# A change to a kernel

A Trainium2 kernel in raw Bass. Each change is traced through the code before it is run; then its result is given, and at the end why.

## The inputs

From the reference program:

~~~python
D_MODEL = 2048
BATCH = 1
SEQ = 256
DEPTH = 1
CHUNK = 64
LEFT_CHUNKS = 8
BAND = LEFT_CHUNKS + 1
MIX_WIDTH = D_MODEL
ATTN_WIDTH = MIX_WIDTH // 2
POOL_WIDTH = MIX_WIDTH - ATTN_WIDTH
HEAD_DIM = 128
N_HEADS = ATTN_WIDTH // HEAD_DIM
REL_CLIP = 128
POOL_WINDOWS = (2, 4, 8, 16)
N_POOL_GROUPS = len(POOL_WINDOWS)
POOL_GROUP = POOL_WIDTH // N_POOL_GROUPS
IN_WIDTH = 3 * ATTN_WIDTH + POOL_WIDTH
D_FF = 5632
CONV_WIDTH = 3
NORM_EPS = 1e-6
CTX_LEN = 256
GRID_W = 64
Q_BLOCK = 128
ROPE_THETA = 10000.0
EPS = 1e-6
ADA_CHUNKS = 6
A_HEADS = 16
A_KV_HEADS = 4
A_HEAD_DIM = 128
B_HEADS = 8
B_HEAD_DIM = 64
B_V_DIM = 2 * B_HEAD_DIM
A_Q = A_HEADS * A_HEAD_DIM
A_KV = A_KV_HEADS * A_HEAD_DIM
B_QK = B_HEADS * 2 * B_HEAD_DIM
B_V = B_HEADS * B_V_DIM
KV_WIDTH = 2 * A_KV + B_QK + B_V
IN_WIDTH_2 = KV_WIDTH + A_Q + B_QK + 2 * D_MODEL
D_FF_2 = -(-8 * D_MODEL // (3 * 256)) * 256
_drawn_inputs = setup_inputs
def setup_inputs(seed=0):
    out = dict(first_inputs(seed))
    for name, value in second_inputs(seed + 1).items():
        if name != "x":
            out[name + "_2"] = value
    return out
def setup_inputs(seed=0):
    import zlib
    import numpy as np
    out = dict(_drawn_inputs(seed))
    spreads = {}
    factors = {'pre_mix_g': 3.209,
     'rel_bias': 4.182,
     'pool_scale': 3.354,
     'post_mix_g': 3.404,
     'pre_ffn_g': 3.423,
     'conv_b': 6.772,
     'post_ffn_g': 4.788,
     'ctx_2': 3.079,
     'b_ada_2': 4.583,
     'norm1_g_2': 8.0,
     'q_norm_a_2': 8.0,
     'k_norm_a_2': 8.0,
     'q_norm_b_2': 8.0,
     'k_norm_b_2': 8.0,
     'lam_q1_2': 8.0,
     'lam_k1_2': 6.489,
     'lam_q2_2': 8.0,
     'lam_k2_2': 8.0,
     'subln_g_2': 29.412,
     'norm2_g_2': 6.624}
    for name, (base, spread) in spreads.items():
        noise = np.random.default_rng([zlib.crc32(name.encode()), seed]).standard_normal(out[name].shape)
        drawn = base * np.exp(spread * noise) if base else spread * noise
        out[name] = __import__('jax').numpy.asarray(drawn.astype(out[name].dtype))
    for name, factor in factors.items():
        out[name] = (out[name] * factor).astype(out[name].dtype)
    return out
~~~

## The kernel

This version passes the check below. Parts that the changes do not touch are left out, as marked.

~~~python
from contextlib import ExitStack
import math
import numpy as np
import concourse.bass as bass
from concourse import mybir
F32 = mybir.dt.float32
F32R = mybir.dt.float32r
ALU = mybir.AluOpType
ACT = mybir.ActivationFunctionType
AX = mybir.AxisListType
ds = bass.ds
P = 128
S = 256
D = 2048
KT = D // P
DFF = 5632
FT = DFF // P
UK = 4
GW = 256
RING = 4
HD = 128
H1 = 8
# ... lines 23 to 29 left out
COND_SLOTS = 4
COND_PARTS = 8
COND_N = D // 4
# ... lines 33 to 36 left out
VEC = {}
# ... lines 38 to 41 left out
    VEC[_name] = _at
    _at += _n
NVEC = _at
# ... lines 45 to 52 left out
        self.after = after
        self.bodies = groups // per_body
# ... lines 55 to 65 left out
        for i, at in enumerate(self.parts_at):
# ... lines 67 to 71 left out
A_STEPS = {"conv": (2, 1), "glu": (2, 1), "down1": 1, "q": 1, "mix_out": 2, "down2": 2, "out": 1}
# ... lines 73 to 80 left out
    for st in stages:
        st.ub, st.gb, st.vb, st.ab, st.ib = u, g, v, a, n
        st.vpb = sum(steps(V_STEPS, st.kind, i) for i in range(st.GB))
        st.apb = sum(steps(A_STEPS, st.kind, i) for i in range(st.GB))
# ... lines 85 to 89 left out
    for st, prior, after in zip(stages, [None] + stages[:-1], stages[1:] + [None]):
        st.prior, st.next = prior, after
    assert n == ADA_ITEMS
    return stages
def build(nc, xT, ctxT, vec, cvec, cst, rel, w_in, pool_w, w_o, w_up, w_down, w_ada, w_in2, w_bra, w_brb, w_out2,
# ... lines 95 to 108 left out
    st_inh = Stage("w_in_head", cols("w_in", 0, 0, GW), 2, 4, "scale", op=0, across=True)
    st_in = Stage("w_in", cols("w_in", 0, 2 * GW, GW), 14, 4, "scale", ada=1, tile0=4)
    st_o = Stage("w_o", cols("w_o", 0, 0, GW), 8, 4, "mix_out", ada=1, op=16)
# ... lines 112 to 133 left out
    with ExitStack() as ctx:
        place = {"at": 4224}
        def here(n_bytes):
            at = place["at"]
# ... lines 138 to 146 left out
        X = sb("x_res", [P, KT, S], F32, here(KT * S * 4))
        xc_at = here(KT * 4 * S * 4)
        XC = sb("operand", [P, KT, 2, 2, S], F32R, xc_at)
        XC32 = sb("operand_scratch", [P, KT, 2, 2, S], F32, xc_at)
        r_at = here(72 * S * 4)
        R = sb("tiles", [P, 72, S], F32, r_at)
# ... lines 153 to 157 left out
        CA = sb("cond_sums", [P, COND_PARTS], F32, here(COND_PARTS * 4))
        IO = sb("ident_ones", [P, 256], F32, here(1024))
        RS = sb("rstd", [P, S], F32, here(S * 4))
        V = sb("vectors", [P, NVEC], F32, here(NVEC * 4 + 28 & ~31))
        MOD = sb("mods", [P, 2 * ADA_ITEMS], F32, here(2 * ADA_ITEMS * 4))
        GS = sb("gain_scale", [P, KT], F32, here(KT * 4))
        SM = sb("small", [P, 40], F32, here(160))
# ... lines 165 to 174 stand in the diff
        gates = nc.dram_tensor("gates_spilled", (P, 32, S), F32).ap()
        PS = ctx.enter_context(nc.psum_tensor("acc", [P, 2, 2, 512], F32))
        TP = ctx.enter_context(nc.psum_tensor("turned", [P, 2, 512], F32))
        NB = ctx.enter_context(nc.psum_tensor("sums", [P, 512], F32))
        CT = ctx.enter_context(nc.psum_tensor("cond_silu_tail", [P, COND_N], F32))
        def sem(name):
            return ctx.enter_context(nc.semaphore(name))
        raw_in = [sem(f"raw_in{i}") for i in range(RING)]
        hi_done = sem("hi_done")
        lo_done = sem("lo_done")
        used = sem("used")
        evac_done = sem("evac_done")
        vstep = sem("vstep")
        astep = sem("astep")
        cond_in = [sem(f"cond_in{i}") for i in range(COND_SLOTS)]
        cond_used = sem("cond_used")
        mods_done = sem("mods_done")
        silu_done = sem("silu_done")
        in_x = [sem(f"in_x{c}") for c in range(4)]
        in_c = [sem(f"in_c{i}") for i in range(2)]
        in_gain, in_vec, in_ones, in_cst, in_att, in_ctx, in_rope = (sem(f"in_{n}") for n in ("gain", "vec", "ones", "cst", "att", "ctx", "rope"))
        sq_ready, acc_ready, sum_ready, root_ready, rstd_ready = (
            sem(n) for n in ("squares_ready", "acc_ready", "sum_ready", "root_ready", "rstd_ready"))
        cleared = sem("acc_cleared")
        op_hi = sem("operand_hi")
        opnd = sem("operand_ready")
        x_new = sem("residual_tile")
# ... lines 202 to 209 stand in the diff
        n_sq, n_sum, n_root, n_inv, n_scaled, n_t1, n_t2, n_rope, n_bcast, n_table, n_late = (
            sem(n) for n in ("n_sq", "n_sum", "n_root", "n_inv", "n_scaled", "n_t1", "n_t2", "n_rope",
                             "n_bcast", "n_table", "n_late"))
        k_swap = [sem(f"key_swapped{i}") for i in range(2)]
        q_swap = [sem(f"query_swapped{i}") for i in range(2)]
        gate_out = [sem(f"gate_out{i}") for i in range(2)]
        gate_a, gate_b = sem("gate_a"), sem("gate_b")
        a_scored, a_neg, a_exp, a_inv, a_prob, a_turned, a_copied, a_summed, a_out = (
            sem(n) for n in ("a_scored", "a_neg", "a_exp", "a_inv", "a_prob", "a_turned", "a_copied", "a_summed",
                             "a_out"))
        b_scored, b_neg, b_exp, b_inv, b_nl, b_p1, b_prob, b_turned, b_copied, b_summed, b_out = (
            sem(n) for n in ("b_scored", "b_neg", "b_exp", "b_inv", "b_nl", "b_p1", "b_prob", "b_turned", "b_copied",
                             "b_summed", "b_out"))
        a_max, b_max = sem("a_max"), sem("b_max")
        lam_exp, lam_sum, lam_vec = sem("lam_exp"), sem("lam_sum"), sem("lam_vec")
        o_sq, o_sum, o_root, o_inv, o_norm = (sem(n) for n in ("o_sq", "o_sum", "o_root", "o_inv", "o_norm"))
        split_hi = sem("split_hi")
        in_ga, in_gb = sem("in_gate_a"), sem("in_gate_b")
        out_stored = sem("out_stored")
# ... lines 229 to 234 left out
        def ast(st, b, gb, i):
            return b * st.apb + (st.ab + sum(steps(A_STEPS, st.kind, x) for x in range(gb)) + i + 1)
        def filled(st, b, j):
# ... lines 238 to 246 stand in the diff
            return st.gb + 2
        def evacuated(st):
            return st.gb + st.G + 2
        def used_all(st):
            return st.ub + st.upb * st.bodies + RING
        def rep(ap, *n):
            return bass.AP(ap.tensor, ap.offset, [ap.ap[0]] + [[0, x] for x in n] + [ap.ap[-1]])
# ... lines 254 to 257 left out
        CH = [(0, 0, 1), (4, 0, 1), (16, 1, 1), (20, 1, 1), (24, 1, 1), (28, 1, 1),
# ... lines 259 to 275 left out
        HR = XC32[:, 13, 1, 1, :]
# ... lines 277 to 311 left out
        def _(sp):
# ... lines 313 to 338 left out
            for n, (k0, k1) in enumerate(((0, 8), (8, 12), (12, 14), (14, KT))):
                sp.wait_ge(evac_done, groups_before(st_d2) + k1 // 2)
                sp.dma_start(out[:, k0:k1, :], X[:, k0:k1, :]).then_inc(out_stored, 16)
            sp.wait_ge(out_stored, 4 * 16)
        @block.gpsimd
# ... lines 344 to 356 stand in the diff
            count = 0
            def step(ins):
                nonlocal count
                count += 1
                ins.then_inc(poolstep, 1)
            for g, w in enumerate(WINDOWS):
                u_t = R[:, 24 + 2 * g:26 + 2 * g, :]
                src, d, turn = u_t, 1, 0
                while d < w:
                    dst = R[:, 52 + 2 * turn:54 + 2 * turn, :]
                    if count:
                        pool.wait_ge(poolstep, count)
# ... lines 369 to 371 left out
                pool.wait_ge(poolstep, count)
                fix = poolfix[:, 32 * g:32 * g + 32].rearrange("p (a t) -> p a t", a=2)[:, :, 0:w - 1]
                step(pool.tensor_tensor(src[:, :, 0:w - 1], src[:, :, 0:w - 1], fix, ALU.mult))
                pool.wait_ge(poolstep, count)
# ... lines 376 to 421 left out
        def _(act):
# ... lines 423 to 426 left out
            def post(st, b, gb):
# ... lines 428 to 435 left out
                elif st.kind in SUMMED:
# ... lines 437 to 446 left out
                    if gain is not None:
                        if st.kind == "down2":
                            act.wait_ge(astep, ast(st, b, gb, 0))
                        for m in range(2):
                            y = R[:, ds(tile + Yt + m, 1), :].rearrange("p a n -> p (a n)")
                            ins = act.activation(y, PS[:, gb % 2, m, 0:S] if st.kind == "mix_out" else y, ACT.Copy,
                                                 scale=V[:, ds(tile + VEC[gain] + m, 1)])
# ... lines 454 to 465 left out
            def newest_tap(st, b, gb):
# ... lines 467 to 471 left out
                for m in range(2):
                    ins = act.activation(Cb[:, m, :], Zp[:, m, 2:S + 2], ACT.Identity, scale=V[:, ds(t2 + m, 1)],
                                         bias=V[:, ds(tb + m, 1)])
                ins.then_inc(astep, 1)
            def body(st, b, final=False, norm=None, then={}):
                for j in range(RING, RING + st.upb):
                    closing = final and st.kind in SUMMED and j - RING == st.last[-1]
                    if closing:
                        post(st, b, st.GB - 1)
                    if j < st.upb or not final:
                        hi(st, b, j)
                    elif st.next is not None:
                        hi(st.next, 0, j - st.upb)
                    if st is st_dn1 and j == RING + 6:
                        act.wait_ge(mod_v, b + 1)
                        act.activation(XC[:, ds(4 * b, 4), 0, 1, :], XC32[:, ds(4 * b, 4), 1, 1, :],
                                       ACT.Copy).then_inc(mod_hi, 1)
                    if st is st_ba and j == RING + 1:
                        for t in GA_AT[2 * b:2 * b + 2]:
                            stored = R[:, t:t + 2, :]
                            act.activation(stored, stored, ACT.Sigmoid).then_inc(gate_a, 1)
                    if st is st_ba and j == RING + 3:
                        if b == 0:
                            act.wait_ge(in_gb, 16)
                            act.wait_ge(evac_done, evacuated(st_g))
                        kept = R[:, 16 + 4 * b:20 + 4 * b, :]
                        act.activation(kept, kept, ACT.Sigmoid).then_inc(gate_b, 1)
                    if st is st_ba and j == RING + 5:
                        act.wait_ge(o_norm, b + 1)
                        act.activation(XC[:, 2 * b:2 * b + 2, 0, 0, :], R[:, 2 * b + 40:2 * b + 42, :],
                                       ACT.Copy).then_inc(split_hi, 1)
                    if st.kind == "glu" and j - RING == st.last[0] + 1:
                        gate_act(st, b)
                    at = j - RING
                    if at in then:
                        then[at]()
                    if norm is not None and at == 5:
                        root(norm)
                    if st.kind == "conv":
                        if st.across and at == st.last[1]:
                            post(st, b, 0)
                        if at in st.last:
                            newest_tap(st, b, st.last.index(at))
                        elif at - 2 == st.last[0]:
                            post(st, b, 0)
                    elif at in st.last and st.kind in LOW_FIRST:
                        low_half(st, b, st.last.index(at))
                    elif at in st.last and not closing:
                        post(st, b, st.last.index(at))
            def run(st):
                alone = not joined(st)
                if st.kind in ("conv", "glu"):
                    for b in range(st.bodies - alone):
                        body(st, b)
                else:
                    with act.Fori(0, st.bodies - alone) as b:
                        body(st, b)
                if alone:
                    body(st, st.bodies - 1, final=True)
            def root(i, n=D):
                act.wait_ge(sum_ready, i + 1)
                act.activation(RS[:], NB[:, 0:S], ACT.Sqrt, bias=SM[:, EPS_C:EPS_C + 1],
                               scale=1.0 / n).then_inc(root_ready, 1)
# ... lines 535 to 544 left out
            for c in range(4):
                act.wait_ge(in_x[c], 16)
                for kt in range(4 * c, 4 * c + 4):
                    act.activation(XC[:, kt, 0, 0, :], X[:, kt, :], ACT.Copy,
                                   scale=V[:, VEC["pre_mix"] + kt:VEC["pre_mix"] + kt + 1]).then_inc(op_hi, 1)
# ... lines 550 to 552 left out
                if c == 0:
                    act.dma_start(V[:, n_gain:NVEC], vec[:, n_gain:NVEC]).then_inc(in_vec, 16)
                    act.dma_start(IO[:], cst[:, 0:256]).then_inc(in_ones, 16)
            act.wait_ge(in_vec, 16)
            act.dma_start(staged, every_partition(0)).then_inc(in_c[0], 16)
            def silu_context():
                act.wait_ge(in_c[0], 16)
                for src, dst in zip(staged_parts, silu_parts):
# ... lines 561 to 567 stand in the diff
                    act.wait_ge(mod_t, modulated(m, i))
                    for kt in range(k0, k0 + n):
# ... lines 570 to 580 stand in the diff
                    w = 128 * (i % 2 + 1)
# ... lines 582 to 588 stand in the diff
                    w = 128 * (n % 2 + 1)
                    act.wait_ge(turned, n + 1)
                    if n >= 2:
                        act.wait_ge(summed, n - 1)
                    act.activation(R[:, 50 + n % 2, 0:w], TP[:, n % 2, 0:w], ACT.Copy).then_inc(pt_copied, 1)
                if i >= 3 and i % 2 == 1:
# ... lines 595 to 604 stand in the diff
            def up_chunk(c):
                for kt in range(4 * c, 4 * c + 4):
                    act.wait_ge(x_new, kt + 1)
                    act.activation(XC[:, kt, 0, 0, :], X[:, kt, :], ACT.Copy,
                                   scale=V[:, VEC["pre_ffn"] + kt:VEC["pre_ffn"] + kt + 1]).then_inc(op_hi, 1)
# ... lines 610 to 612 left out
            body(st_up1h, 0, final=True, norm=2, then={1: lambda: up_chunk(3)})
            act.dma_start(staged, every_partition(1)).then_inc(in_c[1], 16)
            def silu_latent():
# ... lines 616 to 622 stand in the diff
            for b in range(st_up1a.bodies):
                body(st_up1a, b, then={0: silu_latent} if b == 2 else {})
            def context_squares(c):
                act.wait_ge(in_ctx, 32)
                act.activation(XC32[:, 4 * c:4 * c + 4, 1, 1, :], XC32[:, 4 * c:4 * c + 4, 0, 1, :],
# ... lines 628 to 632 left out
            act.activation(CR, NB[:, 0:S], ACT.Sqrt, bias=SM[:, EPS_C:EPS_C + 1], scale=1.0 / D).then_inc(root_ready, 1)
# ... lines 634 to 638 left out
            for k0, n in ((0, 4), (4, 4), (8, 4), (12, 2), (14, 2)):
                act.wait_ge(x_new, KT + k0 + n)
# ... lines 641 to 665 left out
            def norms(s):
# ... lines 667 to 677 left out
                for i, c in job_at(s, 3):
# ... lines 679 to 681 left out
                    act.activation(HR[:, hr_cols(c)], NB[:, hr_cols(c)], ACT.Sqrt, bias=SM[:, EPS_C:EPS_C + 1],
                                   scale=1.0 / (64 if CH[c][1] else HD)).then_inc(n_root, 1)
# ... lines 684 to 697 left out
            def attend_a(n):
# ... lines 699 to 705 left out
                if 0 <= n < NA:
# ... lines 707 to 709 left out
                    act.activation(scr(n % 2), PS[:, 1, n % 2, :].rearrange("p (a n) -> p a n", a=2), ACT.Exp,
                                   bias=SM[:, n % 2:n % 2 + 1], scale=HR[:, 80 + n:81 + n],
                                   accum_out=SM[:, 2 + n % 2:3 + n % 2]).then_inc(a_exp, 1)
# ... lines 713 to 716 left out
            def attend_b(n):
# ... lines 718 to 730 left out
                if 0 <= n < NB_:
# ... lines 732 to 734 left out
                    for x in range(2):
                        e = 2 * (n % 2) + x
                        act.activation(exps_b(n, x), PS[:, 1, x, :].rearrange("p (a n) -> p a n", a=2), ACT.Exp,
                                       bias=SM[:, 6 + e:7 + e], scale=HR[:, 112 + 2 * n + x:113 + 2 * n + x],
                                       accum_out=SM[:, 10 + e:11 + e]).then_inc(b_exp, 1)
# ... lines 740 to 798 left out
            for t, sums in zip(ROOT_AT, (TP[:, 0, :], TP[:, 1, :], PS[:, 1, 0, :], PS[:, 1, 1, :])):
                last = act.activation(R[:, t:t + 2, :], sums.rearrange("p (h n) -> p h n", h=2), ACT.Sqrt,
                                      bias=SM[:, EPS_C:EPS_C + 1], scale=1.0 / HD)
# ... lines 802 to 823 left out
        def _(dve):
# ... lines 825 to 828 left out
            def steps_from(st, b, gb, i):
                def did(ins):
                    nonlocal i
                    ins.then_inc(vstep, 1)
                    i += 1
# ... lines 834 to 840 stand in the diff
                low = PS[:, gb % 2, :, S:2 * S]
                tile = b * (2 * st.GB) + (st.tile0 + 2 * gb)
                if k == "kv":
                    dve.wait_ge(used, grouped(st, b, gb))
                    dve.tensor_copy(R[:, ds(b * (4 * st.GB) + (st.tile0 + 4 * gb), 4), :],
                                    PS[:, gb % 2, :, :].rearrange("p m (a n) -> p (m a) n", a=2)).then_inc(evac_done, 1)
# ... lines 847 to 849 left out
                dve.wait_ge(evac_done, g + 2)
# ... lines 851 to 854 left out
                if k in ("q", "down1"):
                    y = R[:, ds(tile + Yt if k == "down1" else tile, 2), :]
                    dve.wait_ge(astep, ast(st, b, gb, 0))
                    dve.tensor_tensor(y, sums, y, ALU.add).then_inc(evac_done, 1)
                elif k == "glu" and gb % 2 == 0:
# ... lines 860 to 866 stand in the diff
                        did(dve.tensor_tensor(y, y, sums, ALU.add))
                        settled()
                        did(dve.tensor_tensor(y, y, low, ALU.add))
                    elif k == "branch_a":
                        ga = R[:, GA_AT[2 * b + gb]:GA_AT[2 * b + gb] + 2, :]
                        dve.wait_ge(gate_a, 2 * b + gb + 1)
                        dve.tensor_tensor(ga, sums, ga, ALU.mult).then_inc(evac_done, 1)
                    elif k == "branch_b":
# ... lines 875 to 879 left out
                        dve.tensor_tensor(gb_, ga, gb_, ALU.add).then_inc(evac_done, 1)
# ... lines 881 to 918 left out
            def finish(st, b, gb, closing=False):
                k = st.kind
                if k in SUMMED:
                    squared, final = ast(st, b, gb, 0), ast(st, b, gb, A_STEPS[k] - 1)
# ... lines 923 to 945 left out
            def condition(st, b, at):
                for i, part_at in enumerate(st.parts_at):
# ... lines 948 to 957 left out
                    dve.tensor_tensor_reduce(out=rows, in0=rows, in1=(staged_parts if st is st_up1c else silu_parts)[kr],
                                             scale=1.0, scalar=CA[:, h - 1:h] if kr else 0.0, op0=ALU.mult, op1=ALU.add,
                                             accum_out=CA[:, h:h + 1]).then_inc(cond_used, 1)
# ... lines 961 to 964 left out
            def output_norm(b, at):
# ... lines 966 to 970 left out
                elif at == 3:
                    heads = R[:, 2 * b + 40:2 * b + 42, :]
                    dve.wait_ge(o_inv, b * 2 + 2)
                    dve.scalar_tensor_tensor(out=heads, in0=heads, scalar=SM[:, 32:33],
                                             in1=R[:, ROOT_AT[b]:ROOT_AT[b] + 2, :],
                                             op0=ALU.mult, op1=ALU.mult).then_inc(o_norm, 1)
                elif at == 7:
                    dve.wait_ge(split_hi, b + 5)
                    dve.tensor_tensor(XC[:, 2 * b:2 * b + 2, 1, 0, :], R[:, 2 * b + 40:2 * b + 42, :],
                                      XC[:, 2 * b:2 * b + 2, 0, 0, :].bitcast(F32), ALU.subtract).then_inc(opnd, 2)
            def context_operand(b, at):
                if at == 0:
                    dve.tensor_tensor(XC32[:, ds(4 * b, 4), 1, 1, :], XC32[:, ds(4 * b, 4), 0, 1, :], rep(CR, 4),
                                      ALU.mult).then_inc(mod_t, 1)
                elif at == 2:
                    dve.wait_ge(mod_t, b + 1)
                    for x in range(4):
                        v = XC32[:, ds(4 * b + x, 1), 1, 1, :].rearrange("p a n -> p (a n)")
                        last = dve.tensor_scalar(v, v, GS[:, ds(4 * b + x, 1)], MOD[:, ds(4 * b + x, 1)],
                                                 ALU.mult, ALU.add)
                    last.then_inc(mod_v, 1)
                elif at == 8:
# ... lines 993 to 999 stand in the diff
                    if st is st_dn1:
                        context_operand(b, j - RING)
# ... lines 1002 to 1008 stand in the diff
                        lo(st.next, 0, j - st.upb)
                    if gb is not None and gate:
                        evac(st, b, gb)
                    if j - RING in then:
                        then[j - RING]()
                    if norm is not None and j - RING == 5:
                        invert(norm)
                    if st.kind == "conv" and st.across and gb is not None:
                        older_taps(st, b, gb)
                    elif st.kind == "conv" and gb != 0 and (gb == 1 or j - RING == st.last[0] + 1):
                        older_taps(st, b, gb or 0)
                    if gb is not None:
                        finish(st, b, gb, closing=final and gb == st.GB - 1)
                    condition(st, b, j - RING)
            def run(st):
                alone = not joined(st)
                with dve.Fori(0, st.bodies - alone) as b:
                    body(st, b)
                if alone:
                    body(st, st.bodies - 1, final=True)
# ... lines 1029 to 1033 left out
            def clear(ap, value=0.0):
                nonlocal n_clear
                dve.memset(ap, value).then_inc(cleared, 1)
                n_clear += 1
                dve.wait_ge(cleared, n_clear)
# ... lines 1039 to 1043 left out
            def scaled_lo(kt, gain, n_hi, source):
                dve.wait_ge(op_hi, n_hi)
                dve.scalar_tensor_tensor(out=XC[:, kt, 1, 0, :], in0=source, scalar=gain,
                                         in1=XC[:, kt, 0, 0, :].bitcast(F32), op0=ALU.mult,
                                         op1=ALU.subtract).then_inc(opnd, 1)
            gain_col = lambda name, kt: V[:, VEC[name] + kt:VEC[name] + kt + 1]
# ... lines 1050 to 1057 left out
            dve.tensor_scalar(SM[:, 33:34], V[:, VEC["q_a_sw"]:VEC["q_a_sw"] + 1], HD ** -0.5, None, ALU.mult)
            dve.tensor_scalar(SM[:, 34:35], V[:, VEC["q_b_sw"]:VEC["q_b_sw"] + 1], 64 ** -0.5, None, ALU.mult)
            dve.tensor_scalar(SM[:, 32:33], V[:, VEC["subln"]:VEC["subln"] + 1], 1 - LAM_INIT, None,
                              ALU.mult)
            dve.tensor_tensor(SM[:, 28:30], V[:, VEC["lam"]:VEC["lam"] + 4:2], V[:, VEC["lam"] + 1:VEC["lam"] + 4:2],
                              ALU.mult).then_inc(gains, 1)
# ... lines 1064 to 1075 stand in the diff
                    dve.wait_ge(exped, n + 1)
                    dve.reciprocal(SM[:, 4 + n % 2:5 + n % 2], SM[:, 2 + n % 2:3 + n % 2]).then_inc(inverse, 1)
# ... lines 1078 to 1096 stand in the diff
                                         in1=V[:, VEC[gain]:VEC[gain] + KT], op0=ALU.add, op1=ALU.mult
                                         ).then_inc(gains, 1)
                dve.wait_ge(gains, n_gains)
            def add_normed(k0, n, i):
                y = R[:, Yt + k0:Yt + k0 + n, :]
                dve.tensor_tensor(y, y, rep(RS[:], n), ALU.mult).then_inc(y_normed, n)
                dve.wait_ge(y_normed, KT * i + k0 + n)
                dve.tensor_tensor(X[:, k0:k0 + n, :], X[:, k0:k0 + n, :], y, ALU.add).then_inc(x_new, n)
            def up_chunk(k0, n):
                add_normed(k0, n, 0)
                for kt in range(k0, k0 + n):
                    scaled_lo(kt, gain_col("pre_ffn", kt), 2 * KT + kt + 1, X[:, kt, :])
            invert(1)
            for k0, n in BLOCKS[:4]:
                up_chunk(k0, n)
            body(st_up1h, 0, final=True, norm=2, then={1: lambda: up_chunk(*BLOCKS[4])})
# ... lines 1113 to 1125 stand in the diff
            clear(RS[:])
            run(st_dn2)
            def scale_block(m, i):
                k0, n = BLOCKS[i]
                dve.tensor_tensor(R[:, Yt + k0:Yt + k0 + n, :], X[:, k0:k0 + n, :], rep(RS[:], n),
                                  ALU.mult).then_inc(mod_t, 1)
# ... lines 1132 to 1212 left out
            def attend_a(n):
                if 0 <= n < NA:
                    dve.wait_ge(a_scored, n + 1)
                    dve.tensor_reduce(SM[:, n % 2:n % 2 + 1], PS[:, 1, n % 2, :], AX.X, ALU.max,
                                      negate=True).then_inc(a_max, 1)
# ... lines 1218 to 1303 left out
        def _(pe):
            def multiply(st, b, j, fresh, ctx_part=None):
# ... lines 1306 to 1315 left out
                for x in range(UK):
                    kt = UK * u + x
                    first, last = kt == 0, kt == UK * st.U - 1
                    if own and st is not st_ba and x % 2 == 0:
                        pe.wait_ge(opnd, st.op + kt + 2)
                    for m in range(2):
# ... lines 1322 to 1349 left out
                        if st.kind in WIDE:
# ... lines 1351 to 1355 left out
                            pe.matmul(both, h[:, x, f], mov, start=first, stop=False)
                        else:
                            pe.matmul(out_, h[:, x, f], mov[:, 0], start=first, stop=False)
                            pe.matmul(out_, h[:, x, f], mov[:, 1], start=False, stop=False)
# ... lines 1360 to 1366 stand in the diff
                            pe.wait_ge(o_root, 1)
                        pe.wait_ge(evac_done, group(st, b, gb) + (2 if st is st_ba and fresh and gb == 0 else 1))
# ... lines 1369 to 1374 stand in the diff
            def sum_squares(i):
                if i in ACC:
                    st = ACC[i]
                    pe.wait_ge(evac_done, evacuated(st) - 1)
                    pe.matmul(NB[:, 0:S], ones, RS[:], start=True, stop=False)
                    pe.wait_ge(astep, ast(st, st.bodies - 1, st.GB - 1, 0))
# ... lines 1381 to 1385 left out
                else:
# ... lines 1387 to 1389 left out
                    for kt in range(KT):
                        pe.wait_ge(sq_ready, before + kt // 4 + 1 + (i == 5 and kt >= 14))
                        ins = pe.matmul(NB[:, 0:S], ones, R[:, tile + kt, :], start=kt == 0, stop=kt == KT - 1)
# ... lines 1393 to 1418 stand in the diff
            pe.wait_ge(vt_copied, 4)
            for i in range(N + 1):
                if i < N:
# ... lines 1422 to 1424 left out
                    for t in range(i % 2 + 1):
                        ins = pe.transpose(TP[:, i % 2, P * t:P * t + P], R[:, 48 + i % 2, P * t:P * t + P], ident)
                    ins.then_inc(turned, 1)
                if i + 2 < N:
                    score(i + 2)
                if i >= 1:
                    n = i - 1
# ... lines 1432 to 1451 stand in the diff
            body(st_up1h, 0, insert=2)
            run(st_up1a)
            body(st_up1c, 0)
            with pe.Fori(0, st_up1b.bodies - 1) as b:
                body(st_up1b, b)
# ... lines 1457 to 1460 left out
            pe.wait_ge(evac_done, group(st_kvh, 0, 0) + 1)
            sum_squares(4)
            multiply(st_kvh, 0, 0, True, ctx_part=True)
            pe.wait_ge(evac_done, group(st_kvh, 0, 1) + 1)
# ... lines 1465 to 1482 left out
            def head_sums(i, c):
# ... lines 1484 to 1489 left out
                for x in range(4):
                    for t in range(2):
                        at = hr_col(c, x, t)
# ... lines 1493 to 1495 left out
            def broadcast(i, c):
# ... lines 1497 to 1502 left out
                for x in range(4):
                    for t in range(2):
                        at = hr_col(c, x, t)
# ... lines 1506 to 1643 left out
def constants():
    p = np.arange(P)
    fix = np.ones((4, 2, 16), np.float32)
    for g, w in enumerate(WINDOWS):
        fix[g, :, :w - 1] = np.float32(w) / np.arange(1, w, dtype=np.float32)
    parts = [np.eye(P), np.ones((P, P)), np.eye(P)[::-1], (p[:, None] // 64 == p[None, :] // 64).astype(np.float32),
             np.tile(fix.reshape(1, -1), (P, 1)), np.zeros((P, 128))] + rotations()
    return np.ascontiguousarray(np.concatenate(parts, axis=1), dtype=np.float32)
def kernel(**inputs):
# ... lines 1653 to 1658 left out
    by_block = lambda w: np.ascontiguousarray(
# ... lines 1660 to 1667 left out
    vec = np.concatenate(
        [tiles(a[n][0]) for n in ("pre_mix_g", "post_mix_g", "pre_ffn_g", "post_ffn_g", "norm1_g_2", "norm2_g_2")]
        + [taps(a["conv_w"][0]), tiles(a["conv_b"][0]), tiles(a["pool_scale"][0]),
           column(a["q_norm_a_2"][0]), column(a["k_norm_a_2"][0]), twice(a["q_norm_b_2"][0]), twice(a["k_norm_b_2"][0])]
        + [column(a[n][0]) for n in ("lam_q1_2", "lam_k1_2", "lam_q2_2", "lam_k2_2")]
        + [b_ada[:, :2 * KT], b_ada, column(a["subln_g_2"][0]),
# ... lines 1674 to 1683 stand in the diff
        "w_ada": np.concatenate([turned[:, :COND_N], turned[:, :ADA_CTX * 2 * D], turned], axis=1),
        "w_in2": by_block(a["w_in_2"][0]), "w_bra": by_block(a["w_br_a_2"][0]),
        "w_brb": by_block(a["w_br_b_2"][0]), "w_out2": by_block(a["w_out_2"][0]), "w_fg": by_block(a["w_ff_gate_2"][0]),
        "w_fu": by_block(a["w_ff_up_2"][0]), "w_fd": by_block(a["w_ff_down_2"][0]),
# ... lines 1688 to 1696 left out
~~~

## The check

Each version is built for the chip and then run in the instruction-level simulator with its race detector on. The run must end, and the outputs must be finite and agree with the reference within bounds. A version can fail by a data race, a semaphore race, a deadlock, NaN or inf, wrong values, a read of memory that it has not written, or a refusal by the build. The simulator fills memory that was never written with NaN and refuses most reads of bytes that still belong to an earlier tile.

## Change 1, to the kernel above

~~~diff
--- before.py
+++ after.py
@@ -165,10 +165,9 @@
         assert place["at"] <= nc.sbuf_usable_end, (place["at"], nc.sbuf_usable_end)
         ident, ones = IO[:, 0:128], IO[:, 128:256]
         scr = lambda kt: XC32[:, kt, :, 1, :]
-        flip = XC32[:, 13, 0, 1, 0:128]
         halves = XC32[:, 13, 0, 1, 128:256]
         CR = R[:, 55, :]
-        hankel = lambda h: XC32[:, h // 2, h % 2, 1, :]
+        bias = lambda h: XC32[:, h // 2, h % 2, 1, :]
         poolfix = XC32[:, 13, 1, 1, :]
         EPS_C, NEGLAM = 20, 21
         Yt = 56
@@ -202,8 +201,9 @@
         y_normed = sem("normed_chunk")
         y_pool = sem("normed_chunk_pool")
         mod_t, mod_v, mod_hi, gains = sem("mod_scaled"), sem("mod_value"), sem("mod_hi"), sem("gains")
-        q_scaled, vt_turned, vt_copied, masked, pooled, poolstep = (
-            sem(n) for n in ("q_scaled", "vt_turned", "vt_copied", "masked", "pooled", "poolstep"))
+        pool_summed = sem("pool_summed")
+        vt_turned, vt_copied, masked, pooled, poolstep = (
+            sem(n) for n in ("vt_turned", "vt_copied", "masked", "pooled", "poolstep"))
         scored, neg_max, exped, inverse, probs, turned, pt_copied, summed = (
             sem(n) for n in ("scored", "neg_max", "exped", "inverse", "probs", "turned", "pt_copied", "summed"))
         v2_turned, v2_copied = sem("v2_turned"), sem("v2_copied")
@@ -238,9 +238,15 @@
             return b * (st.upb // RING * 16) + ((st.ub + j) // RING + 1) * 16
         def grouped(st, b, gb):
             return unit(st, b, st.last[gb]) + 1 + RING
+        HI_ORDER = [x for i in range(2 * H1 + 3) for x in (([("head", (i - 3) // 2)] if i >= 3 and i % 2 else [])
+                                                            + ([("pool", i - 10)] if 10 <= i < 18 else []))]
+        LO_ORDER = [x for i in range(2 * H1 + 4) for x in (([("head", (i - 4) // 2)] if i >= 4 and i % 2 == 0 else [])
+                                                            + ([("pool", i - 11)] if 11 <= i < 19 else []))]
+        made = lambda order, what, i: KT + order.index((what, i)) + 1
         staged = R[:, Yt:Yt + 8, :].rearrange("p a n -> p (a n)")
         silu_parts = [CV[:, COND_N * i:COND_N * i + COND_N] for i in range(3)] + [CT[:]]
         staged_parts = [staged[:, COND_N * i:COND_N * i + COND_N] for i in range(4)]
+        pool_sum = lambda j: (NB, CT)[j % 2][:, 0:S]
         def joined(st):
             return st.next is not None and st.kind not in SUMMED
         def groups_before(st):
@@ -344,13 +350,12 @@
         def _(pool):
             pool.wait_ge(hi_done, unit(st_in, 0, 0) + 1)
             for kt in range(4):
-                pool.dma_start(XC32[:, kt, :, 1, :], bass.AP(
-                    rel.tensor, 2 * kt * rel.shape[1], [[1, P], [rel.shape[1], 2], [1, S]])).then_inc(in_att, 16)
+                pool.dma_start(XC32[:, kt, :, 1, :], rel[:, 2 * kt:2 * kt + 2, :]).then_inc(in_att, 16)
             pool.dma_start(XC32[:, 13, :, 1, :], cst[:, C_FLIP:C_FLIP + 512].rearrange(
                 "p (a n) -> p a n", a=2)).then_inc(in_cst, 16)
             pool.dma_start(R[:, 32:40, :], pool_w).then_inc(in_cst, 16)
             pool.wait_ge(in_att, 64)
-            pool.memset(XC32[64:128, 0:4, :, 1, 192:256], -1e30).then_inc(masked, 1)
+            pool.memset(XC32[0:64, 0:4, :, 1, 192:256], -1e30).then_inc(masked, 1)
             pool.wait_ge(masked, 1)
             pool.wait_ge(evac_done, evacuated(st_in))
             pool.wait_ge(in_cst, 32)
@@ -561,7 +566,13 @@
                     act.activation(dst, src, ACT.Silu).then_inc(silu_done, 1)
             body(st_inh, 0, final=True, norm=0, then={**{c: lambda c=c: square_chunk(c, 0) for c in range(4)},
                                                       4: silu_context})
-            run(st_in)
+            def keep_values(j):
+                act.wait_ge(vt_turned, j + 1)
+                act.activation(R[:, 40 + 2 * j:42 + 2 * j, :], TP[:, j % 2, :].rearrange("p (a n) -> p a n", a=2),
+                               ACT.Copy).then_inc(vt_copied, 1)
+            with act.Fori(0, st_in.bodies - 1) as b:
+                body(st_in, b)
+            body(st_in, st_in.bodies - 1, then={at: lambda j=j: keep_values(j) for j, at in enumerate((2, 4, 6, 7))})
             def modulated_hi(m, base, blocks):
                 for i in blocks:
                     k0, n = BLOCKS[i]
@@ -570,11 +581,6 @@
                         ins = act.activation(XC[:, kt, 0, 0, :], R[:, Yt + kt, :], ACT.Identity, scale=GS[:, kt:kt + 1],
                                              bias=MOD[:, base + kt:base + kt + 1])
                     ins.then_inc(mod_hi, 1)
-            act.wait_ge(evac_done, evacuated(st_in))
-            for j in range(4):
-                act.wait_ge(vt_turned, j + 1)
-                act.activation(R[:, 40 + 2 * j:42 + 2 * j, :], TP[:, j % 2, :].rearrange("p (a n) -> p a n", a=2),
-                               ACT.Copy).then_inc(vt_copied, 1)
             N = 2 * H1
             for i in range(N + 3):
                 if i < N:
@@ -582,7 +588,8 @@
                     act.wait_ge(neg_max, i + 1)
                     if i >= 2:
                         act.wait_ge(turned, i - 1)
-                    act.activation(R[:, 48 + i % 2, 0:w], PS[:, i % 2, 0, 0:w], ACT.Exp, bias=SM[:, i % 2:i % 2 + 1],
+                    act.activation(R[:, 48 + i % 2, 0:w], R[:, 64 + i % 2, 0:w], ACT.Exp, scale=-1.0,
+                                   bias=SM[:, i % 2:i % 2 + 1],
                                    accum_out=SM[:, 2 + i % 2:3 + i % 2]).then_inc(exped, 1)
                 if 1 <= i <= N:
                     n = i - 1
@@ -595,10 +602,13 @@
                     h = (i - 3) // 2
                     act.wait_ge(summed, 2 * h + 2)
                     act.activation(XC[:, h, 0, 0, :], PS[:, h % 2, 1, 0:S], ACT.Copy).then_inc(op_hi, 1)
-            for j in range(8):
-                act.wait_ge(summed, N + j + 1)
-                act.activation(XC[:, 8 + j, 0, 0, :], PS[:, j % 2, 1, 0:S], ACT.Copy,
-                               scale=V[:, VEC["pool_scale"] + j:VEC["pool_scale"] + j + 1]).then_inc(op_hi, 1)
+                if 10 <= i < 18:
+                    j = i - 10
+                    act.wait_ge(pool_summed, j + 1)
+                    act.activation(XC[:, 8 + j, 0, 0, :], pool_sum(j), ACT.Copy,
+                                   scale=V[:, VEC["pool_scale"] + j:VEC["pool_scale"] + j + 1]).then_inc(op_hi, 1)
+            act.wait_ge(opnd, 2 * KT)
+            act.activation(CT[:], staged_parts[3], ACT.Silu).then_inc(silu_done, 1)
             act.activation(SM[:, 36:37], SM[:, EPS_C:EPS_C + 1], ACT.Sqrt)
             run(st_o)
             root(1)
@@ -616,7 +626,7 @@
                 act.wait_ge(in_c[1], 16)
                 act.activation(staged, staged, ACT.Silu).then_inc(silu_done, 1)
             def keep_latent():
-                act.wait_ge(silu_done, 5)
+                act.wait_ge(silu_done, 6)
                 act.wait_ge(cond_used, COND_SLOTS + ADA_CTX * COND_PARTS)
                 for src, dst in zip(staged_parts, silu_parts):
                     act.activation(dst, src, ACT.Copy).then_inc(silu_done, 1)
@@ -834,7 +844,7 @@
                 def settled(n=1):
                     dve.wait_ge(vstep, vst(st, b, gb, i - n))
                 return did, settled
-            def evac(st, b, gb):
+            def evac(st, b, gb, first=False):
                 g = group(st, b, gb)
                 k = st.kind
                 sums = PS[:, gb % 2, :, 0:S]
@@ -860,7 +870,10 @@
                     dve.wait_ge(astep, ast(st, b, gb, 0))
                     dve.tensor_tensor(Gb[:], sums, Gb[:], ALU.add).then_inc(evac_done, 1)
                 else:
-                    if k == "scale":
+                    if k == "scale" and (st is st_inh or first):
+                        dve.scalar_tensor_tensor(out=R[:, ds(tile, 2), :], in0=sums, scalar=HD ** -0.5,
+                                                 in1=rep(RS[:], 2), op0=ALU.mult, op1=ALU.mult).then_inc(evac_done, 1)
+                    elif k == "scale":
                         dve.tensor_tensor(R[:, ds(tile, 2), :], sums, rep(RS[:], 2), ALU.mult).then_inc(evac_done, 1)
                     elif k == "down2":
                         y = R[:, ds(tile + Yt, 2), :]
@@ -993,7 +1006,7 @@
                     dve.wait_ge(mod_hi, b + 1)
                     dve.tensor_tensor(XC[:, ds(4 * b, 4), 1, 1, :], XC32[:, ds(4 * b, 4), 1, 1, :],
                                       XC[:, ds(4 * b, 4), 0, 1, :].bitcast(F32), ALU.subtract).then_inc(opnd, 4)
-            def body(st, b, final=False, norm=None, then={}):
+            def body(st, b, final=False, norm=None, then={}, first=False):
                 for j in range(RING, RING + st.upb):
                     gb = st.last.index(j - RING) if j - RING in st.last else None
                     gate = st.kind in ("glu", *LOW_FIRST)
@@ -1002,7 +1015,7 @@
                     if st is st_ba:
                         output_norm(b, j - RING)
                     if gb is not None and not gate:
-                        evac(st, b, gb)
+                        evac(st, b, gb, first)
                     if j < st.upb or not final:
                         lo(st, b, j)
                     elif st.next is not None:
@@ -1064,12 +1077,22 @@
             dve.wait_ge(gains, 1)
             body(st_inh, 0, final=True, norm=0)
             dve.wait_ge(silu_done, 4)
-            run(st_in)
+            body(st_in, 0, first=True)
+            with dve.Fori(1, st_in.bodies) as b:
+                body(st_in, b)
+            dve.wait_ge(masked, 1)
             dve.wait_ge(evac_done, evacuated(st_in))
-            dve.tensor_scalar(R[:, 0:8, :], R[:, 0:8, :], HD ** -0.5, None, ALU.mult).then_inc(q_scaled, 1)
-            clear(RS[:])
             N = 2 * H1
             for i in range(N + 4):
+                if i < N:
+                    h, b = divmod(i, 2)
+                    w = 128 * (b + 1)
+                    dve.wait_ge(scored, i + 1)
+                    if i >= 2:
+                        dve.wait_ge(exped, i - 1)
+                    dve.tensor_tensor_reduce(out=R[:, 64 + b, 0:w], in0=PS[:, b, 0, 0:w],
+                                             in1=bias(h)[:, P * (1 - b):P * (1 - b) + w], scale=-1.0, scalar=3e38,
+                                             op0=ALU.add, op1=ALU.min, accum_out=SM[:, b:b + 1]).then_inc(neg_max, 1)
                 if 1 <= i <= N:
                     n = i - 1
                     w = 128 * (n % 2 + 1)
@@ -1078,19 +1101,17 @@
                     dve.wait_ge(inverse, n + 1)
                     dve.tensor_scalar(R[:, 48 + n % 2, 0:w], R[:, 48 + n % 2, 0:w], SM[:, 4 + n % 2:5 + n % 2], None,
                                       ALU.mult).then_inc(probs, 1)
-                if i < N:
-                    w = 128 * (i % 2 + 1)
-                    dve.wait_ge(scored, i + 1)
-                    dve.tensor_reduce(SM[:, i % 2:i % 2 + 1], PS[:, i % 2, 0, 0:w], AX.X, ALU.max,
-                                      negate=True).then_inc(neg_max, 1)
                 if i >= 4 and i % 2 == 0:
                     h = (i - 4) // 2
-                    dve.wait_ge(op_hi, KT + h + 1)
+                    dve.wait_ge(op_hi, made(HI_ORDER, "head", h))
                     dve.tensor_tensor(XC[:, h, 1, 0, :], PS[:, h % 2, 1, 0:S], XC[:, h, 0, 0, :].bitcast(F32),
                                       ALU.subtract).then_inc(opnd, 1)
-            for j in range(8):
-                scaled_lo(8 + j, gain_col("pool_scale", j), KT + H1 + j + 1, PS[:, j % 2, 1, 0:S])
+                if 11 <= i < 19:
+                    j = i - 11
+                    scaled_lo(8 + j, gain_col("pool_scale", j), made(HI_ORDER, "pool", j), pool_sum(j))
+            clear(RS[:])
             clear(Zp[:, :, 0:2])
+            dve.wait_ge(silu_done, 5)
             run(st_o)
             def modulation_gain(gain, base, n_gains):
                 dve.scalar_tensor_tensor(out=GS[:], in0=MOD[:, base:base + KT], scalar=1.0,
@@ -1113,13 +1134,13 @@
             run(st_up1a)
             dve.wait_ge(mods_done, ADA_CTX + 1)
             modulation_gain("norm1", KT, 2)
-            dve.wait_ge(silu_done, 5)
+            dve.wait_ge(silu_done, 6)
             body(st_up1c, 0, final=True)
             run(st_up1b)
             dve.wait_ge(root_ready, 4)
             dve.reciprocal(CR, CR).then_inc(rstd_ready, 1)
             dve.wait_ge(rstd_ready, 4)
-            dve.wait_ge(silu_done, 9)
+            dve.wait_ge(silu_done, 10)
             run(st_dn1)
             run(st_up2)
             dve.wait_ge(evac_done, evacuated(st_up2))
@@ -1360,7 +1381,7 @@
                         ins = pe.matmul(out_, l[:, x, f], mov[:, 0], start=False, stop=last)
                 if ctx_part is not True:
                     ins.then_inc(used, 1)
-            def body(st, b, fresh=True, insert=None):
+            def body(st, b, fresh=True, insert=None, then={}):
                 for j, (gb, u) in enumerate(st.entries):
                     if u == 0:
                         if st is st_ba and gb:
@@ -1369,6 +1390,8 @@
                     multiply(st, b, j, fresh and gb == 0)
                     if insert is not None and (j == 5 if st.across else gb == u == 0):
                         sum_squares(insert)
+                    if j in then:
+                        then[j]()
             def run(st):
                 with pe.Fori(0, st.bodies) as b:
                     body(st, b)
@@ -1393,26 +1416,27 @@
                 ins.then_inc(sum_ready, 1)
             pe.sem_inc(used, RING)
             body(st_inh, 0, insert=0)
-            run(st_in)
-            pe.wait_ge(in_cst, 32)
-            pe.wait_ge(evac_done, evacuated(st_in))
-            pe.wait_ge(masked, 1)
-            for j in range(4):
+            def turn_values_1(j):
+                if j == 0:
+                    pe.wait_ge(evac_done, groups_before(st_in) + 10)
                 if j >= 2:
                     pe.wait_ge(vt_copied, j - 1)
                 for x in range(4):
                     h, tb = 4 * (j % 2) + x, j // 2
                     ins = pe.transpose(TP[:, j % 2, P * x:P * x + P], R[:, 16 + h, P * tb:P * tb + P], ident)
                 ins.then_inc(vt_turned, 1)
-            pe.wait_ge(q_scaled, 1)
+            with pe.Fori(0, st_in.bodies - 1) as b:
+                body(st_in, b)
+            body(st_in, st_in.bodies - 1, then={at: lambda j=j: turn_values_1(j) for j, at in enumerate((1, 3, 5, 6))})
             N = 2 * H1
             def score(n):
                 h, b = divmod(n, 2)
                 w = P * (b + 1)
                 if n >= 2:
-                    pe.wait_ge(exped, n - 1)
-                pe.matmul(PS[:, n % 2, 0, 0:w], R[:, h, P * b:P * b + P], R[:, 8 + h, 0:w], start=True, stop=False)
-                pe.matmul(PS[:, n % 2, 0, 0:w], flip, hankel(h)[:, P * (1 - b):P * (1 - b) + w], start=False,
+                    pe.wait_ge(neg_max, n - 1)
+                else:
+                    pe.wait_ge(evac_done, evacuated(st_in) - 1 + n)
+                pe.matmul(PS[:, n % 2, 0, 0:w], R[:, h, P * b:P * b + P], R[:, 8 + h, 0:w], start=True,
                           stop=True).then_inc(scored, 1)
             score(0)
             score(1)
@@ -1432,20 +1456,24 @@
                     h, b = divmod(n, 2)
                     pe.wait_ge(pt_copied, n + 1)
                     if b == 0 and h >= 2:
-                        pe.wait_ge(opnd, KT + h - 1)
+                        pe.wait_ge(opnd, made(LO_ORDER, "head", h - 2))
                     for t in range(b + 1):
                         ins = pe.matmul(PS[:, h % 2, 1, P * b:P * b + P],
                                         R[:, 40 + 4 * t + h // 2, P * (h % 2):P * (h % 2) + P],
                                         R[:, 50 + n % 2, P * t:P * t + P], start=t == 0, stop=t == b)
                     ins.then_inc(summed, 1)
-            for j in range(8):
-                g = j // 2
-                pe.wait_ge(pooled, g + 1)
-                pe.wait_ge(opnd, KT + H1 + j - 1)
-                for c in range(2):
-                    ins = pe.matmul(PS[:, j % 2, 1, 0:S], R[:, 32 + 2 * g + c, P * (j % 2):P * (j % 2) + P],
-                                    R[:, 24 + 2 * g + c, :], start=c == 0, stop=c == 1)
-                ins.then_inc(summed, 1)
+                if 8 <= i < 16:
+                    j = i - 8
+                    if j == 0:
+                        pe.wait_ge(in_cst, 32)
+                        pe.wait_ge(cond_used, COND_SLOTS + st_o.ib * COND_PARTS)
+                    pe.wait_ge(pooled, j // 2 + 1)
+                    if j >= 2:
+                        pe.wait_ge(opnd, made(LO_ORDER, "pool", j - 2))
+                    for c in range(2):
+                        ins = pe.matmul(pool_sum(j), R[:, 32 + 2 * (j // 2) + c, P * (j % 2):P * (j % 2) + P],
+                                        R[:, 24 + 2 * (j // 2) + c, :], start=c == 0, stop=c == 1)
+                    ins.then_inc(pool_summed, 1)
             pe.wait_ge(opnd, 2 * KT)
             run(st_o)
             sum_squares(1)
@@ -1674,10 +1702,10 @@
            np.roll(a["q_norm_a_2"][0], HD // 2).reshape(P, 1), twice(np.roll(a["q_norm_b_2"][0], 32))], axis=1)
     feature_major = lambda v: np.ascontiguousarray(v.T.reshape(KT, P, S).transpose(1, 0, 2))
     reach = a["rel_bias"].shape[2] // 2
-    order = np.clip(S - 1 - np.arange(S + P - 1), -reach, reach) + reach
+    order = np.clip(P + np.arange(P)[:, None] - np.arange(S)[None, :], -reach, reach) + reach
     arrays = {
         "xT": feature_major(a["x"][0]), "ctxT": feature_major(a["ctx_2"][0]), "vec": np.ascontiguousarray(vec),
-        "cst": constants(), "rel": np.ascontiguousarray(a["rel_bias"][0][:, order]), "w_in": by_block(a["w_in"][0]),
+        "cst": constants(), "rel": np.ascontiguousarray(a["rel_bias"][0][:, order].transpose(1, 0, 2)), "w_in": by_block(a["w_in"][0]),
         "pool_w": np.ascontiguousarray(a["pool_w"][0].reshape(8, P, 256).transpose(1, 0, 2)),
         "w_o": by_block(a["w_o"][0]), "w_up": by_block(a["w_up"][0]), "w_down": by_block(a["w_down"][0]),
         "cvec": c_rows,
~~~

### Trace

**Step 1. The hunks in order.**
- Names: `flip` goes; `bias(h)` is a view of XC32[:, h//2, h%2, 1, :]. `pool_summed` replaces `q_scaled`.
- Helpers: `HI_ORDER`, `LO_ORDER`, `made`; `pool_sum(j)` alternates the NB and CT banks.
- Pool queue: plain `rel` loads, mask moved to partitions 0:64.
- ACT: last `st_in` body unrolled with `keep_values`; Exp reads R[:, 64 + i % 2]; pool heads move into the loop; CT is rebuilt; `silu_done` counts rise by one.
- DVE: q scaling folded into `evac`; `tensor_tensor_reduce` adds the bias and takes the max; `lo` steps reordered; `clear(RS[:])` later.
- PE: `then` hook, `turn_values_1`, scores without the flip matmul, pool matmuls at 8 <= i < 16.
- Host: `rel` becomes [P, H1, S].

**Step 2. Bias values.** Old: row p' of the Hankel view held offset 255-p'-c, and the flip made it 128+p-c. New: `P + np.arange(P)[:, None] - np.arange(S)[None, :]` is 128+p-c. For b=0 the slice starts at column 128, giving p-t; for b=1 it starts at 0, giving 128+p-t. The old mask on rows 64:128 becomes rows 0:64 after the reversal, columns 192:256 unchanged. `transpose(1, 0, 2)` gives [P, H1, S], and `rel[:, 2 * kt:2 * kt + 2, :]` is [128,2,256], matching its destination. The values agree.

**Step 3. Softmax sign.** The reduce makes -(score+bias) in R[64+b] and its minimum, which is -max, in SM[b]. Exp takes -1.0 times that plus SM[b], which is s-max. A masked entry becomes +1e30, below the 3e38 start, and its exponential is 0. The instruction has one PSUM input, and the form with `scale`, `scalar` and `accum_out` is already used in `condition`. The arithmetic holds.

**Step 4. Does DVE read the bias before the load and mask land?** Pool waits `in_att` 64, memsets, then increments `masked`; DVE has `dve.wait_ge(masked, 1)` before the loop. That closes it.

**Step 5. Q scaling.** Tiles 0..7 are q. `st_inh` yields 0..3; `st_in` has tile0=4 and two groups per body, so body 0 writes 4..7. `st is st_inh or first` covers exactly these, and `dve.Fori(1, st_in.bodies)` does the rest. The group count per body is left out, but GA_AT[2 * b + gb] and GS-style indexing fit two, and the `then` indexes up to 7 fit upb=8.

**Step 6. V transposes inside the last body.** V tiles 16..23 are groups 6..9, so ten groups: `groups_before(st_in) + 10` is exact, given the +2 base in `groups_before`. PE turns after units 1, 3, 5, 6; ACT copies at 2, 4, 6, 7. Turn 2 waits `vt_copied` 1 (ACT at 2), turn 3 waits 2 (ACT at 4). If a ring slot holds ACT's hi at position p until PE finishes unit p, then position 4 needs unit 4 and position 7 needs unit 7; PE reaches both without a later ACT copy. TP banks differ from the open group's PS bank, so its accumulation is untouched. R[40:48] is otherwise written by no printed line here. No cycle.

**Step 7. `final` omitted for the unrolled body.** `joined(st)` is true for "scale", provided it is not in SUMMED, so the old `run` also called `body(st, b)` with no final. The units that run past are treated identically.

**Step 8. Score slots.** `score(0)` waits evacuated-1, so group 12 has left PS[:,0]; `score(1)` waits for group 13 in PS[:,1]. For n >= 2, `neg_max` n-1 means the reduce of n-2 finished, and DVE is now the only reader of that bank. R[64+b] and SM[b] are rewritten only after `exped` i-1, the Exp of i-2. SM[2+i%2] is protected by `turned` i-1, which follows `probs`. All reuse is ordered.

**Step 9. Counts.** ACT order: heads at i=3,5..17, pools at 10..17, head first. DVE: heads at 4,6..18, pools at 11..18, head first. Both lists mirror the code and hold 16 entries, so `op_hi` and `opnd` end at 32, which `st_o` and `up_chunk` expect.

**Step 10. Can the earlier pool matmuls deadlock?** PE trip i (j=i-8) waits for `lo` of pool j-2, in DVE trip i+1. For i=12, DVE trip 13 needs `scored` 14 (PE trip 11), `exped` 13 (ACT trip 12), and ACT pool 2 in trip 12, which needs `pool_summed` 3 (PE trip 10). ACT trip 12 also copies n=11, needing `turned` 12 (PE trip 11). Nothing there needs the rest of PE trip 12. First trips: DVE 1 makes probs 0, PE 0 turns it and issues score 2, DVE 2 takes it. Last: PE 15 waits pool 5, DVE 16, whose head 6 needs `summed` 14 from PE 14. The chain advances.

**Step 11. NB and CT.** NB's last reader was the norm 0 root, which precedes `rstd` and every evacuation PE waited on. CT holds the fourth silu part, read by `condition` on DVE. PE waits `cond_used` at COND_SLOTS + st_o.ib*COND_PARTS before pool 0; `keep_latent` uses the same base form. From j=2, `opnd` for j-2 covers the DVE read, which itself follows ACT's read through `op_hi`. The Trainium skill states that two engines in one bank and quadrant collide even when both read; here those reads are serial.

**Step 12. Is CT rebuilt correctly?** `silu_context` wrote Silu from staged into other buffers, so R[56:64] still holds the raw context. The new scratch is R[64] and R[65], outside it, and the V copies go to 40..47. ACT waits `opnd` 32, whose last entry is pool 7 in CT, then rebuilds; DVE waits `silu_done` 5 before `st_o`. ACT itself later writes the y tiles; those over `staged_parts[3]` wait through `used` for PE units whose `lo` DVE makes after its wait for `silu_done` 5. Counts then are 6 for latent and 10 after four copies, matching the altered waits.

**Step 13. Removed waits.** `in_cst` moves to j == 0, ahead of the R[32:40] read. `masked` moved to DVE. `ident` shares one DMA with `ones`, which `sum_squares(0)` already reads. The `clear(RS[:])` still follows every evacuation that reads RS, and `st_o` comes after it. Context reloads over the bias columns sit in omitted lines.

**Step 14. Weighing.** No printed line yields a fault. The riskiest new access is the pool matmul into CT, closed by the `cond_used` wait and by `silu_done` 5 on the rebuild. Residual doubt lies in omitted waits and the min form of the reduce. The forecast is a pass.

Verdict before the run: it passes the check (chance of passing: 80 in 100).

### Result

The version passed the check. It also gave the right result on a Trainium2 chip.

## Why change 1 passed

A near version failed with a data race:

~~~text
PsumBankConflict: PSUM bank conflict (core 0): Activation READ(sums) and the earlier PE WRITE(sums) both use PSUM bank 6, partitions 0-31, and nothing orders them: the earlier instruction is PE instruction #1612 and engine Activation is only synchronized with PE instructions through #1608.
Prior Instruction I-11956 :  PE Matmult out=[dt.float32@sums_set+256:[[512, 128], [1, 256]]] in=[dt.float32@tiles_68_set+6400:[[18432, 128], [1, 256]], dt.float32@tiles_68_set+8576:[[18432, 128], [1, 128]]] start_tensor_calc=False stop_tensor_calc=True tile_size=(128, 128) tile_position=(0, 0)  update:S[pool_summed]++1
[cut]
~~~

From that version to this one:

~~~diff
--- before.py
+++ after.py
@@ -247,5 +247,5 @@
         silu_parts = [CV[:, COND_N * i:COND_N * i + COND_N] for i in range(3)] + [CT[:]]
         staged_parts = [staged[:, COND_N * i:COND_N * i + COND_N] for i in range(4)]
-        pool_sum = lambda j: NB[:, S * (j % 2):S * (j % 2) + S]
+        pool_sum = lambda j: (NB, CT)[j % 2][:, 0:S]
         def joined(st):
             return st.next is not None and st.kind not in SUMMED
@@ -608,4 +608,6 @@
                     act.activation(XC[:, 8 + j, 0, 0, :], pool_sum(j), ACT.Copy,
                                    scale=V[:, VEC["pool_scale"] + j:VEC["pool_scale"] + j + 1]).then_inc(op_hi, 1)
+            act.wait_ge(opnd, 2 * KT)
+            act.activation(CT[:], staged_parts[3], ACT.Silu).then_inc(silu_done, 1)
             act.activation(SM[:, 36:37], SM[:, EPS_C:EPS_C + 1], ACT.Sqrt)
             run(st_o)
@@ -625,5 +627,5 @@
                 act.activation(staged, staged, ACT.Silu).then_inc(silu_done, 1)
             def keep_latent():
-                act.wait_ge(silu_done, 5)
+                act.wait_ge(silu_done, 6)
                 act.wait_ge(cond_used, COND_SLOTS + ADA_CTX * COND_PARTS)
                 for src, dst in zip(staged_parts, silu_parts):
@@ -1110,4 +1112,5 @@
             clear(RS[:])
             clear(Zp[:, :, 0:2])
+            dve.wait_ge(silu_done, 5)
             run(st_o)
             def modulation_gain(gain, base, n_gains):
@@ -1132,5 +1135,5 @@
             dve.wait_ge(mods_done, ADA_CTX + 1)
             modulation_gain("norm1", KT, 2)
-            dve.wait_ge(silu_done, 5)
+            dve.wait_ge(silu_done, 6)
             body(st_up1c, 0, final=True)
             run(st_up1b)
@@ -1138,5 +1141,5 @@
             dve.reciprocal(CR, CR).then_inc(rstd_ready, 1)
             dve.wait_ge(rstd_ready, 4)
-            dve.wait_ge(silu_done, 9)
+            dve.wait_ge(silu_done, 10)
             run(st_dn1)
             run(st_up2)
@@ -1464,4 +1467,5 @@
                     if j == 0:
                         pe.wait_ge(in_cst, 32)
+                        pe.wait_ge(cond_used, COND_SLOTS + st_o.ib * COND_PARTS)
                     pe.wait_ge(pooled, j // 2 + 1)
                     if j >= 2:
~~~

The place most easily broken is PE writing one pool product while ACT still reads the one before. ACT's read of product j waits only `pool_summed` at j + 1; nothing holds PE's product j + 1 behind that read. Here `(NB, CT)[j % 2][:, 0:S]` puts neighbours in different banks. A bank is reused two products later, after `pe.wait_ge(opnd, made(LO_ORDER, "pool", j - 2))`, and DVE's `lo` itself follows ACT's read through `op_hi`.

The near version used the two halves of NB. Its message shows PE writing `sums_set+256` from tile offset 6400 = 25 × 256, which is j = 1, c = 1, while ACT reads the same bank ordered only through PE #1608. That read is of j = 0: ACT's reads of later products wait for `pool_summed` 2 or more, and this very matmul raises it to 2. The deciding rule, same bank and partitions with no order, is in the message. The Trainium skill agrees: different columns of one bank still collide.

CT had to be borrowed safely: the `cond_used` wait keeps PE's writes behind earlier `condition` reads. After `opnd` 32 ACT rebuilds CT from `staged_parts[3]`, and `dve.wait_ge(silu_done, 5)` holds DVE's `run(st_o)` until then. Dropping any of these is not run.

The trace in hindsight. Step 11 decided it, with steps 1 and 12: alternating banks, the `opnd` wait for j - 2, the `cond_used` wait and the rebuild of CT. Step 10's trips recount correctly: PE trip 12 waits for pool 2, made in DVE trip 13, and PE trip 15 for pool 5, made in DVE trip 16.

Step 6 says R[40:48] "is otherwise written by no printed line here". That is true of this stage alone: `output_norm` later writes `R[:, 2 * b + 40:2 * b + 42, :]`.

Step 5 guessed two groups per body and 8 units, and step 6 supposed the ring's release rule; both rest on left-out lines. Step 13 left later reloads open. The simulator pass settles the bias sign, the min reduce and the counts for this run; the separate chip run gave the right result.

To carry over. When PSUM results are double-buffered so that one engine writes the next while another reads the last, check that the two buffers lie in different banks, not only different columns; if a bank is borrowed, check the waits before its first write and before its restored contents are read.
